# A change to a kernel

A Trainium2 kernel in raw Bass. Each change is traced through the code before it is run; then its result is given, and at the end why.

## The inputs

From the reference program:

~~~python
D_MODEL = 1024
BATCH = 1
SEQ = 1024
DEPTH = 1
DEC_BATCH = 1
DEC_SEQ = 64
PAST_LEN = 256
CHUNK = 64
MIX_WIDTH = D_MODEL
S5_WIDTH = MIX_WIDTH // 2
S5_GROUP = 16
S5_GROUPS = S5_WIDTH // S5_GROUP
S5_STATE = 64
GDN_WIDTH = MIX_WIDTH - S5_WIDTH
GDN_HEAD_DIM = 128
GDN_HEADS = GDN_WIDTH // GDN_HEAD_DIM
CONV_WIDTH = 4
CONV_CH = 3 * GDN_WIDTH
D_FF = -(-8 * D_MODEL // (3 * 256)) * 256
OFF_Q = S5_WIDTH
OFF_K = OFF_Q + GDN_WIDTH
OFF_V = OFF_K + GDN_WIDTH
OFF_Z = OFF_V + GDN_WIDTH
OFF_B = OFF_Z + GDN_WIDTH
OFF_A = OFF_B + GDN_HEADS
IN_COLS = OFF_A + GDN_HEADS
SPLITS = (OFF_Q, OFF_K, OFF_V, OFF_Z, OFF_B, OFF_A)
ALPHA = (2 * DEPTH) ** 0.25
BETA_INIT = (8 * DEPTH) ** -0.25
LN_EPS = 1e-5
RMS_EPS = 1e-6
kernel_name = 'hymba_s5_gdn_deepnorm_adaln_stream_step'
F32 = jnp.float32
~~~

The reference program's inputs, by name, type and shape:

~~~text
x_prompt: float32 [1, 1024, 1024]
x_sample: float32 [1, 64, 1024]
state_s5_re: float32 [1, 1, 32, 64]
state_s5_im: float32 [1, 1, 32, 64]
state_gdn: float32 [1, 1, 4, 128, 128]
cache_gdn_conv: float32 [1, 1, 3, 1536]
c_prompt: float32 [1, 1024]
c_sample: float32 [1, 1024]
w_ada: float32 [1, 1024, 6144]
b_ada: float32 [1, 6144]
w_in: float32 [1, 1024, 2568]
s5_a_re: float32 [1, 32, 64]
s5_a_im: float32 [1, 32, 64]
s5_log_dt: float32 [1, 32]
s5_b_re: float32 [1, 32, 64, 16]
s5_b_im: float32 [1, 32, 64, 16]
s5_c_re: float32 [1, 32, 16, 64]
s5_c_im: float32 [1, 32, 16, 64]
s5_d: float32 [1, 512]
w_s5_glu: float32 [1, 512, 1024]
gdn_conv_w: float32 [1, 4, 1536]
gdn_a_log: float32 [1, 4]
gdn_dt_bias: float32 [1, 4]
gdn_norm_g: float32 [1, 128]
w_out: float32 [1, 1024, 1024]
ln1_g: float32 [1, 1024]
ln1_b: float32 [1, 1024]
w_ffn_up: float32 [1, 1024, 5632]
w_ffn_down: float32 [1, 2816, 1024]
ln2_g: float32 [1, 1024]
ln2_b: float32 [1, 1024]
~~~

## The kernel

This version passes the check below. Parts that the changes do not touch are left out, as marked.

~~~python
import concourse.bass as bass
from concourse import mybir
from contextlib import ExitStack
F32 = mybir.dt.float32
F32R = mybir.dt.float32r
ALU = mybir.AluOpType
ACT = mybir.ActivationFunctionType
P = 128
D_MODEL, SEQ, DEC_SEQ = 1024, 1024, 64
TOK = SEQ + DEC_SEQ
KD = D_MODEL // P
TILES = -(-TOK // P)
# ... lines 13 to 22 left out
HEADS, HD = 4, 128
# ... lines 24 to 28 left out
D_FF = 2816
FB = D_FF // P
# ... lines 31 to 85 left out
def stream_step(nc, I, O, DR):
    ctx = ExitStack()
    with ctx:
        on = {name: ctx.enter_context(nc.semaphore(name)) for name in SIGNALS}
        for name, slots in SIGNALS_OF_SLOTS.items():
            on[name] = [ctx.enter_context(nc.semaphore(f"{name}{n}")) for n in range(slots)]
# ... lines 92 to 95 left out
        def at(name, shape, off, dt=F32):
            n = 4
            for d in shape[1:]:
                n *= d
            t = nc.alloc_sbuf_tensor_at(name, shape, dt, offset=off)
            return t, off + (n + 31) // 32 * 32
# ... lines 102 to 132 left out
        (hT_hi, hT_lo), R2 = seq(R1, ("hT_hi", [P, KD, TOK], F32R), ("hT_lo", [P, KD, TOK], F32R))
        (wraw, whi, wlo), R3 = seq(R2, ("wraw", [P, 2, 1024]), ("whi", [P, 2, 1024], F32R), ("wlo", [P, 2, 1024], F32R))
        (rawrow, convrow, urow, wtap), rows_end = seq(
            R3, ("rawrow", [P, 2, RAWW]), ("convrow", [P, 2, ROWW]), ("urow", [P, STEP, W5]), ("wtap", [P, 2, CONVW]))
# ... lines 137 to 149 left out
        assert endS <= R1 + (R2 - R1) // 2
# ... lines 151 to 154 left out
        assert WO2 == R3 + KD * D_MODEL * 4
# ... lines 156 to 159 left out
        mixT, _ = at("mixT", [P, KD, TOK], R1 + (R2 - R1) // 2)
        (xs, wada, modrow, csil4), _ = seq(
            R3, ("xs", [P, D_MODEL]), ("wada", [P, 4, KD, ADA_N]), ("modrow", [P, 2, ADA_N]), ("csil4", [P, KD, 32]))
        (xnT,), _ = seq(R1, ("xnT", [P, KD, TOK]))
        (hraw,), _ = seq(R1 + (R2 - R1) // 2, ("hraw", [P, KD, TOK]))
        (xall,), _ = seq(R1 + (R2 - R1) // 2, ("xall", [P, PTILES, D_MODEL]))
        (wo_hi, g1r, xt, xn2, hp2, otmp), WO3 = seq(
            R3, ("wo_hi", [P, KD, D_MODEL], F32R), ("g1r", [P, D_MODEL]), ("xt", [P, 2, D_MODEL]),
            ("xn2", [P, 2, D_MODEL]), ("hp2", [P, KD, P]), ("otmp", [P, D_MODEL]))
        assert endD <= WO3
        (sc,), _ = seq(WO3 + KD * D_MODEL * 4, ("sc", [P, 2, 12, HEADS]))
        (wo_raw,), _ = seq(WO3, ("wo_raw", [P, KD, D_MODEL]))
        (wo_lo,), _ = seq(WO3, ("wo_lo", [P, KD, D_MODEL], F32R))
        (wada2,), _ = seq(WO3, ("wada2", [P, 2, KD, ADA_N]))
        (g1s,), _ = seq(base + 5 * P * 4, ("g1s", [P, D_MODEL]))
        (ln1r,), ln1r_end = seq(tables_at, ("ln1r", [P, 2, D_MODEL]))
        assert ln1r_end <= tables_end
        GW, HALF, NC = 3 * P, TOK // 2, TOK // 4
        (Tf, Thi, wraw1, whi1, wlo1), _ = seq(
            R3, ("Tf", [P, 4, 4, HALF]), ("Thi", [P, 4, 4, HALF], F32R), ("wraw1", [P, 2, 1024]), ("whi1", [P, 2, 1024], F32R),
            ("wlo1", [P, 2, 1024], F32R))
        T_AT, X_AT = R3 + 4 * 4 * HALF * 4, R3 + 2 * 4 * 4 * HALF * 4
        (Tlo,), _ = seq(R3, ("Tlo", [P, 4, 4, HALF], F32R))
        (sil0,), _ = seq(tables_at, ("sil0", [P, TOK]))
        (sil1,), _ = seq(base + P * 4, ("sil1", [P, TOK]))
        sil = (sil0, sil1)
        (raw0, sums, rh01, rl01), _ = seq(R2, ("raw0", [P, 2, 1024]), ("sums", [P, 4, 512]),
                                          ("rh01", [P, 2, 512], F32R), ("rl01", [P, 2, 512], F32R))
        (raw1, rh23, rl23), _ = seq(X_AT, ("raw1", [P, 2, 1024]), ("rh23", [P, 2, 512], F32R), ("rl23", [P, 2, 512], F32R))
        (free_hi,), _ = seq(R1, ("free_hi", [P, 4, TOK]))
        (free_lo,), _ = seq(R1 + KD * TOK * 4, ("free_lo", [P, 4, TOK]))
# ... lines 191 to 193 left out
        HROW, QW, QB = TOK * 4, D_MODEL // 2, D_MODEL // 2 * 4
        HI_AT, LO_AT = R1, R1 + KD * HROW
        QUARTER = 4 * HALF * 4
        def piece(name, at_):
            return at(name, [P, QW], at_)[0][:]
        first, second = (lambda at_, k: at_ + k * HROW), (lambda at_, k: at_ + k * HROW + HALF * 4)
        spare = T_AT + 2 * QUARTER
        SUM_AT = tables_at + TOK * 4
        (hsam, rA5), hsam_end = seq(R2, ("hsam", [P, FB, DEC_SEQ]), ("rA5", [P, QW]))
        assert hsam_end <= R2 + 2 * 1024 * 4
        (sums12,), sums_end = seq(SUM_AT, ("sums12", [P, 2, QW]))
        assert sums_end <= R1
        (statp, rstp), stat_end = seq(base + P * 4 + TOK * 4, ("statp", [P, TILES, 16]), ("rstp", [P, TILES, 2]))
        assert stat_end <= base + 6 * P * 4 + 7 * P * 4
        sums34 = free_lo[:, 2:4, HALF:HALF + QW]
        rA = ([piece(f"rA{n}", first(LO_AT, n)) for n in range(4)] + [piece("rA4", spare + 3 * QB), rA5[:], piece("rA6", second(LO_AT, 0)), piece("rA7", spare + 2 * QB)])
        rW = [piece(f"rW{n}", first(HI_AT, n)) for n in range(4)] + [piece(f"rW{4 + n}", R3 + 2 * QUARTER + n * QB) for n in range(4)]
        rX = [at("rX0", [P, 2, QW], spare)[0][:], at("rX1", [P, 2, QW], X_AT + 2 * 1024 * 4)[0][:],
              free_hi[:, 0:2, HALF:HALF + QW], free_hi[:, 2:4, HALF:HALF + QW]]
        slots = []
        for n, at_ in enumerate((R3 + 3 * QUARTER, T_AT + 3 * QUARTER, R3, T_AT, R3 + QUARTER, T_AT + QUARTER)):
            slots.append(at(f"split{n}", [P, 4, QW], at_, F32R)[0])
        (u3acc, _, dtmp, g2r), _ = seq(X_AT, ("u3acc", [P, 4, QW]), ("rX1_room", [P, 2, QW]), ("dtmp", [P, D_MODEL]), ("g2r", [P, 2, D_MODEL]))
        (wsum,), _ = seq(X_AT + 2 * 1024 * 4 + 2 * D_MODEL * 4, ("wsum", [P, 2, D_MODEL]))
        (p1acc, u1acc), _ = seq(R2 + 2 * 1024 * 4, ("p1acc", [P, 4, QW]), ("u1acc", [P, 4, QW]))
        (ln2r,), _ = seq(tables_at, ("ln2r", [P, 2, D_MODEL]))
        accA = [at(f"accA{r}", [P, D_MODEL], HI_AT + (4 + r) * HROW)[0] for r in range(4)]
        accB = [at(f"accB{r}", [P, D_MODEL], LO_AT + (4 + r) * HROW)[0] for r in range(4)]
        (accS,), _ = seq(base + P * 4, ("accS", [P, D_MODEL]))
# ... lines 223 to 225 left out
        def since(name, value):
            return COUNTED_ON[name][1] + count(value)
# ... lines 228 to 266 left out
        def x_tile(t):
            return xall[:, t, :] if t < PTILES else xs[0:DEC_SEQ, :]
# ... lines 269 to 287 left out
        def loads_projection(sp):
# ... lines 289 to 300 left out
            def batch(b):
                for n, j in enumerate(order_of(b)):
                    sp.wait_ge(on["w_lo"], count(b * 4 + (NU + n - 1)))
                    sp.dma_start(wraw[:, n % 2, :].rearrange("p (k n) -> p k n", k=KD), win[:, :, bass.ds(b * P + (j + 1) * 512, P)]).then_inc(on["raw"][n % 2], 16)
                    if n == 1:
# ... lines 306 to 308 left out
                        for s in range(STEP):
                            sp.dma_start(Ud[s * S5_J:(s + 1) * S5_J, :, :], DR["u"][bass.ds(b * GB, GB), :, s, :].rearrange("g j n -> j g n")).then_inc(on["ud"], 16)
# ... lines 311 to 324 left out
        def first_masks(pool):
            g = Steps(pool, on["pool_step"])
            pool.memset(csil4[:], 0.0).then_inc(on["first"], 1)
            g(pool.memset(ident[:], 0.0))
            pool.affine_select(out=ident[:], in_=ident[:], compare_op=ALU.not_equal, fill=1.0, base=0, pattern=[[-1, P]],
                               channel_multiplier=1).then_inc(on["first"], 1)
# ... lines 331 to 607 left out
        def s5_store(sp, b):
            sp.wait_ge(on["s5_gelu"], count(b + 1))
            for t in range(STEP):
                sp.dma_start(DR["y"][bass.ds(b * GB, GB), :, t, :].rearrange("g i w -> i g w"), G[t * S5_J:(t + 1) * S5_J, :, :]).then_inc(on["y_stored"], 16)
# ... lines 612 to 714 left out
        def gates_decay(dve):
# ... lines 716 to 721 left out
            dve.memset(gcol[DEC_SEQ:P, GATE, TILES - 1, :], 0.0).then_inc(on["gate_g"], 1)
# ... lines 723 to 828 left out
        def gdn_loads(sp, rows):
# ... lines 830 to 845 left out
            def decay_rows(t):
                sp.dma_start(drow[:, t % 2, :, :], DR["dec"][t * HEADS:(t + 1) * HEADS, :].unsqueeze(0).to_broadcast([P, HEADS, P])).then_inc(on[f"drow{t % 2}"], 16)
# ... lines 848 to 851 left out
            sp.dma_start(DR["dec"][:, :], decT[0:TILES * HEADS, :]).then_inc(on["dec_st"], 16)
# ... lines 853 to 889 left out
            sp.dma_start(g1s[0:DEC_SEQ, :], mod_row_of(1, G1_AT, DEC_SEQ)).then_inc(on["g1_row"], 16)
            for n in range(2):
                sp.dma_start(ln1r[:, n, :], I["ln_rows"][n:n + 1, :].to_broadcast([P, D_MODEL])).then_inc(on["ln1_rows"], 16)
# ... lines 893 to 896 left out
        def gdn_pe(pe):
# ... lines 898 to 1021 left out
            for t in range(TILES):
                n, more = t + 1, t + 1 < TILES
# ... lines 1024 to 1047 left out
        def gdn_act(act):
# ... lines 1049 to 1120 left out
            for t in range(TILES):
                n, more = t + 1, t + 1 < TILES
# ... lines 1123 to 1216 left out
        def gdn_dve(dve):
# ... lines 1218 to 1308 left out
            for t in range(TILES):
                n, more = t + 1, t + 1 < TILES
# ... lines 1311 to 1414 left out
        def wo_pe(pe, turn_o):
# ... lines 1416 to 1423 left out
            def step(t, s):
# ... lines 1425 to 1427 left out
                for k in range(KD):
                    pe.wait_ge(on["w_lo"], count(R_WO + k + 1))
                    for h in range(2):
                        cols = slice(h * 512, (h + 1) * 512)
# ... lines 1432 to 1548 left out
        def wo_pool(pool):
            pool.wait_ge(on["g1_row"], 32)
            pool.tensor_scalar(g1r[:], g1r[:], 1.0, None, ALU.add).then_inc(on["o_g1"], 1)
            pool.tensor_scalar(g1s[0:DEC_SEQ, :], g1s[0:DEC_SEQ, :], 1.0, None, ALU.add).then_inc(on["o_g1"], 1)
# ... lines 1553 to 1563 left out
        def mod_row_of(stream, at_col, n):
            return DR["mod"][stream:stream + 1, at_col:at_col + D_MODEL].to_broadcast([n, D_MODEL])
        def wo_loads(sp):
# ... lines 1567 to 1569 left out
            def step(t, s):
                n = tile_rows(t)
                sp.wait_ge(on["x1_ready"], since("x1_ready", t + 1))
                sp.dma_start(DR["x1"][tile_cols(t), :], xt[0:n, s, :]).then_inc(on["x1_st"][s], 16)
                sp.wait_ge(on["o_n2"], since("o_n2", t + 1))
                sp.wait_ge(on["x1_st"][s], count((t - s) * 8 + 16))
                if isinstance(t, int) and t >= PTILES - 2:
                    if t == PTILES - 2:
                        sp.dma_start(xt[0:DEC_SEQ, 0, :], I["x_sample"]).then_inc(on["xt"][0], 16)
                else:
                    nxt = bass.ds(t * P + 2 * P, P) if not isinstance(t, int) else slice((t + 2) * P, (t + 3) * P)
                    sp.dma_start(xt[:, s, :], I["x_prompt"][nxt, :]).then_inc(on["xt"][s], 16)
            wo_steps(sp, step)
        wup = I["w_up"].rearrange("(k p) n -> p k n", p=P)
        AHEAD = 4
        KH = FB // 2
        RING = len(slots)
# ... lines 1587 to 1608 stand in the diff
            IN += [("X", HALF_STEP.index(s - X_LATER))] if s - X_LATER in HALF_STEP else []
            IN += [("xB", XB_STEP.index(s))] if s in XB_STEP else []
            IN += [("hsam", 0)] if s == HSAM_STEP else []
            IN += [("g2", G2_STEP.index(s))] if s in G2_STEP else []
            IN += [("xA", XA_STEP.index(s))] if s in XA_STEP else []
            IN += [("xS", 0)] if s == XS_STEP else []
            IN += [("ln2", LN2_STEP.index(s))] if s in LN2_STEP else []
        MIXED = []
        for scaled, added in (("p1", "Bl"), ("u3", "Br"), ("c22", "Ar")):
            MIXED += [(scaled, 0)]
            for r in range(3):
                MIXED += [(scaled, r + 1), (added, r)]
# ... lines 1621 to 1628 left out
        XB, YB, ZB = (0, 1), (6, 7), (2, 5)
        blk = lambda kh, nh: (slice(4 * kh, 4 * kh + 4), slice(nh * HALF, (nh + 1) * HALF))
        TB1, TB3, TB4, TB2 = range(4)
        PRODUCTS = (("a", (0, 0), XB, "b", (0, 0)), ("s", S2, YB, "t", TB2), ("s", S1, ZB, "t", TB1), ("s", S3, YB, "t", TB3),
                    ("a", (0, 1), XB, "b", (1, 0)), ("a", (1, 1), YB, "t", TB4), ("s", S4, ZB, "b", (1, 1)))
# ... lines 1634 to 1636 left out
        tmp = [t[:, k, HALF:TOK] for t in (free_hi, free_lo) for k in range(4)]
        p1, U2, U3, C22, C21, C12 = tmp[0:6]
        chunk = lambda ap, c: ap[:, c * NC:(c + 1) * NC]
        def pairs(e, pair):
            pair(2, 2)
            pair(3, 3)
            with e.Fori(0, (FB - 6) // 4) as q:
                for m in range(4, 8):
                    pair(q * 4 + m, m)
            pair(FB - 2, FB - 2)
            pair(FB - 1, FB - 1)
        def operand(i, n, m):
            kind, at = PRODUCTS[n][0:2]
            if kind == "s":
                return sums[:, at, :]
            return pair_raw[m % 2][:, at[0], at[1] * 512:(at[1] + 1) * 512]
# ... lines 1653 to 1664 left out
            dve.tensor_tensor(ring_lo[slot4(m, n)], operand(i, n, m), ring_hi[slot4(m, n)].bitcast(F32), ALU.subtract).then_inc(on["st_lo"], 1)
        wd_of = lambda w: w.rearrange("(b p) n -> p b n", p=P)
        def ffn_loads(sp):
            def up_load(j):
                sp.dma_start(wraw1[:, j, :].rearrange("p (k n) -> p k n", k=KD),
# ... lines 1670 to 1676 stand in the diff
                    sp.wait_ge(on["st_sum"], since("st_sum", (i - 4) * 4 + 4))
                for j in range(2):
                    at = i * P + j * D_FF
                    cols = slice(at, at + P) if isinstance(i, int) else bass.ds(at, P)
                    sp.dma_start(pair_raw[m % 2][:, j, :].rearrange("p (k n) -> p k n", k=KD), wup[:, :, cols]).then_inc(on[f"st_in{m % 2}"], 16)
# ... lines 1682 to 1689 stand in the diff
                if not (isinstance(i, int) and i == 0):
                    sp.wait_ge(on["t_st"], since("t_st", i * 8))
                sp.dma_start(wsum[:], wd_of(I["w_down"])[:, two_rows(i), :]).then_inc(on["t_in"], 16)
            def wsum_store(i):
                sp.wait_ge(on["t_sum"], since("t_sum", i * 2 + 4))
                sp.dma_start(wd_of(DR["wt"])[:, two_rows(i), :], wsum[:]).then_inc(on["t_st"], 16)
            def sums_store(i):
                sp.wait_ge(on["s_sum"], since("s_sum", i * 2 + 4))
                for n, t in ((0, sums12[:]), (1, sums34)):
                    row = slice(i + n, i + n + 1) if isinstance(i, int) else bass.ds(i + n, 1)
                    sp.dma_start(DR["sums"][:, row, :, :].squeeze(1), t).then_inc(on["s_st"], 16)
            def turn(i, m):
# ... lines 1702 to 1707 left out
                if not (isinstance(i, int) and i + 2 >= FB):
                    pair_load(i + 2, m + 2)
                if isinstance(i, int) and i == FB - 1:
# ... lines 1711 to 1713 left out
                if m % 2 == 0:
                    sums_store(i - 2)
                    wsum_load(i - 2)
            def fetch(key, to, of):
                n = IN_AT[key]
                if n >= 8:
# ... lines 1720 to 1726 stand in the diff
                    return DR["hid"][:, 2 * k, 0:QW]
                if q == Q4:
                    return DR["hid"][:, 2 * k + 1, QW:2 * QW]
                if q == Q2:
                    return DR["hid"][:, 2 * k + 1, 0:QW]
                row, n = {Q5: (0, 0), Q6: (0, 1), Q7: (1, 0), Q3: (1, 1)}[q]
                sp.wait_ge(on["s_st"], since("s_st", 32 * (k + 1)))
                return DR["sums"][:, 2 * k + row, n, :]
            def weights_of(q, k):
                row, half = {Q1: (0, 0), Q2: (1, 0), Q3: (1, 1), Q5: (0, 0), Q7: (0, 1), Q4: (1, 0), Q6: (1, 1)}[q]
                if q in (Q1, Q2, Q3):
                    of = I["w_down"]
                else:
                    of = DR["wt"]
                    sp.wait_ge(on["t_st"], since("t_st", 16 * (k + 1)))
                at_ = (2 * k + row) * P
                return of[at_:at_ + P, half * QW:(half + 1) * QW]
            def load_step(s):
                q, k = divmod(s, KH)
                if s >= len(rA):
                    sp.wait_ge(on["f_lo"], since("f_lo", s - len(rA) + 1))
                fetch(("A", s), raw_a(s), tokens_of(q, k))
                if s >= len(rW):
                    sp.wait_ge(on["d_lo"], since("d_lo", s - len(rW) + 1))
                fetch(("W", s), raw_w(s), weights_of(q, k))
            def load_rows(h):
                if h >= len(rX):
                    sp.wait_ge(on["f_half"], since("f_half", h - len(rX) + 1))
                fetch(("X", h), rX[h % len(rX)], I["w_down"][h * P:(h + 1) * P, :].rearrange("p (e n) -> p e n", e=2))
            def load_x1(key, t, to):
                n = tile_rows(t)
                fetch(key, to[0:n, :], DR["x1"][t * P:t * P + n, :])
# ... lines 1759 to 1763 left out
                sp.dma_start(out, acc_of(p)[0:n, :]).then_inc(on[f"y_st{p % 3}"], 16)
            def down_loads():
                for s in range(STEPS):
                    if s == 0:
# ... lines 1768 to 1776 stand in the diff
                    if s - X_LATER in HALF_STEP:
                        load_rows(HALF_STEP.index(s - X_LATER))
                    if s in XB_STEP:
# ... lines 1780 to 1792 stand in the diff
                    if s == G2_STEP[1]:
                        fetch(("g2", 1), g2r[0:DEC_SEQ, 1, :], mod_row_of(1, G2_AT, DEC_SEQ))
                    if s in XA_STEP:
                        r = XA_STEP.index(s)
                        load_x1(("xA", r), 4 + r, accA[r])
                    if s == XS_STEP:
                        load_x1(("xS", 0), PTILES, accS)
                    if s in LN2_STEP:
                        n = LN2_STEP.index(s)
                        fetch(("ln2", n), ln2r[:, n, :], I["ln_rows"][2 + n:3 + n, :].to_broadcast([P, D_MODEL]))
# ... lines 1803 to 1820 left out
        def ffn_pool(pool):
# ... lines 1822 to 1835 left out
            def row_sums(i):
                done = lambda n: pool.wait_ge(on["t_sum"], since("t_sum", i * 2 + n))
                h0, h1 = slice(0, QW), slice(QW, D_MODEL)
# ... lines 1839 to 1850 left out
            row_sums(FB - 2)
# ... lines 1852 to 1855 left out
        def down_pool(pool):
            h0, h1 = slice(0, QW), slice(QW, D_MODEL)
            def left_of_A(r):
                landed(pool, "xA", r)
                pool.wait_ge(on["mixed"], mixed_at("c21", r))
                pool.tensor_tensor(accA[r][:, h0], accA[r][:, h0], u1acc[:, r, :], ALU.add).then_inc(on["f_add"], 1)
            def rows_of_S():
                n = DEC_SEQ
                landed(pool, "xS", 0)
                pool.wait_ge(on["f_tmp"], 2)
                pool.tensor_tensor(accS[0:n, :], accS[0:n, :], dtmp[0:n, :], ALU.add).then_inc(on["f_add"], 1)
            def right_of_B(r):
                pool.wait_ge(on["p_read"], since("p_read", 16 + r + 1))
                pool.tensor_tensor(accB[r][:, h1], accB[r][:, h1], p1acc[:, r, :], ALU.add).then_inc(on["f_add"], 1)
            def spread(p):
                n = tile_rows(ENDS[p])
                pool.wait_ge(on["f_mv"], since("f_mv", p + 1))
                pool.tensor_scalar(rstp[0:n, p, 0:1], statp[0:n, p, 13:14], LN_EPS / ALPHA ** 2, None, ALU.add).then_inc(on["f_p"], 1)
                pool.wait_ge(on["f_p"], since("f_p", p + 1))
                pool.tensor_tensor(rstp[0:n, p, 0:1], rstp[0:n, p, 0:1], mhalf[0:n, 0:1], ALU.pow).then_inc(on["f_rs"], 1)
            def shifted(p):
                n = tile_rows(ENDS[p])
                pool.wait_ge(on["f_sc"], since("f_sc", PASS2.index(p) + 1))
                pool.wait_ge(on["y_ready"], since("y_ready", p))
                pool.tensor_tensor(acc_of(p)[0:n, :], acc_of(p)[0:n, :], ln2r[0:n, 1, :], ALU.add).then_inc(on["y_ready"], 1)
            for n, c in ((P, 0), (DEC_SEQ, 1)):
                landed(pool, "g2", c)
# ... lines 1883 to 1900 stand in the diff
                if p in PASS2:
                    shifted(p)
        def down_pe(pe):
            def bank_free(q, r):
                n = 4 * q + r
                if n in (2, 3):
                    pe.wait_ge(on["st_sil"], since("st_sil", (FB - 3) * 4 + 2))
                elif n in (4, 5):
                    pe.wait_ge(on["st_u"], since("st_u", (FB - 3) * 10 + 8))
                elif n == 6:
                    pe.wait_ge(on["st_u"], since("st_u", (FB - 2) * 10))
                elif 7 <= n < 11:
                    pe.wait_ge(on["p_kept"], since("p_kept", n - 7 + 1))
                elif n >= 11:
                    pe.wait_ge(on["p_read"], since("p_read", n - 7 - 4 + 1))
            def products(q, k, r):
                s = q * KH + k
                rows = slice(r * P, (r + 1) * P)
                for m, (a, w) in enumerate(((h_hi_of(s), w_hi_of(s)), (h_hi_of(s), w_lo_of(s)), (h_lo_of(s), w_hi_of(s)))):
                    last = pe.matmul(ps[down_bank(q, r)][:], a[:, rows], w, start=(k == 0 and m == 0), stop=(k == KH - 1 and m == 2))
# ... lines 1921 to 1924 left out
            def half_tile(b):
                if b == 0:
                    pe.wait_ge(on["st_u"], since("st_u", (FB - 2) * 10))
                    landed(pe, "hsam", 0)
                landed(pe, "X", b)
                for h in range(2):
                    last = pe.matmul(ps[HALF_BANK][64 * h:64 * h + 64, :], hsam[:, b, :], rX[b % len(rX)][:, h, :], start=(b == 0), stop=(b == FB - 1))
                last.then_inc(on["f_half"], 1)
            for q in range(7):
                for k in range(KH):
                    s = q * KH + k
                    if s in HALF_STEP:
                        half_tile(HALF_STEP.index(s))
                    if s >= LAST:
                        break
                    step_in(s)
                    for r in range(4):
# ... lines 1942 to 1944 left out
                        if k == KH - 1:
                            last.then_inc(on["f_tile"], 1)
                    if k < KH - 1:
                        last.then_inc(on["f_dn"], 1)
            for r in range(4):
                for s in range(LAST, STEPS):
                    if r == 0:
                        step_in(s)
                    last = products(Q2, s - Q2 * KH, r)
                last.then_inc(on["f_tile"], 1)
        def ffn_pe(pe):
            for j in range(2):
                ffn_block(pe, 1, j)
            def pair(i, m):
                first = isinstance(i, int) and i == 2
                u, before = (i - 2) * 10, (i - 3) * 10
                for n, (kind, at, banks, against, b) in enumerate(PRODUCTS):
                    pe.wait_ge(on["st_lo"], since("st_lo", nth(i, n) + 1))
                    if first and against == "t":
                        pe.wait_ge(on["t_f"], since("t_f", {TB2: 9, TB1: 10, TB3: 11, TB4: 12}[b]))
                    for c in range(2):
                        if n == 1 and not first:
                            pe.wait_ge(on["st_u"], since("st_u", before + (7 + c)))
                        if n == 0:
                            if first:
# ... lines 1970 to 1972 left out
                        if n == 2:
                            if first:
# ... lines 1975 to 1980 left out
                        if n == 4:
                            pe.wait_ge(on["st_p1"], since("st_p1", (i - 2) * 2 + (1 + c)))
# ... lines 1983 to 1987 left out
                        for k in range(4):
                            if against == "t":
                                cols = slice(c * NC, (c + 1) * NC)
                                b_hi, b_lo = Thi[:, b, k, cols], Tlo[:, b, k, cols]
                            else:
                                cols = slice(b[1] * HALF + c * NC, b[1] * HALF + (c + 1) * NC)
                                b_hi, b_lo = hT_hi[:, 4 * b[0] + k, cols], hT_lo[:, 4 * b[0] + k, cols]
                            ks = slice(k * P, (k + 1) * P)
# ... lines 1996 to 2001 left out
        def down_hi(act, s):
            q, k = divmod(s, KH)
            if s == 0:
                act.wait_ge(on["st_mm"], since("st_mm", nth(FB - 1, 1) * 2 + 2))
            if s == 2:
# ... lines 2007 to 2014 stand in the diff
            act.activation(h_hi_of(s), raw_a(s), ACT.Copy).then_inc(on["f_hi"], 1)
        def slot_free(e, s):
            q, k = divmod(s, KH)
            if k == KH - 1:
                e.wait_ge(on["f_tile"], since("f_tile", 4 * q + 4))
            else:
                e.wait_ge(on["f_dn"], since("f_dn", q * (KH - 1) + k + 1))
        def down_lo(dve, s):
            dve.wait_ge(on["d_hi"], since("d_hi", s + 1))
            dve.tensor_tensor(w_lo_of(s), raw_w(s), w_hi_of(s).bitcast(F32), ALU.subtract).then_inc(on["d_lo"], 1)
            dve.wait_ge(on["f_hi"], since("f_hi", s + 1))
            dve.tensor_tensor(h_lo_of(s), raw_a(s), h_hi_of(s).bitcast(F32), ALU.subtract).then_inc(on["f_lo"], 1)
# ... lines 2027 to 2033 stand in the diff
                act.wait_ge(on["f_rs"], since("f_rs", p + 1))
                act.wait_ge(on["f_xg"], since("f_xg", p + 1))
                act.activation(acc_of(p)[0:n, :], acc_of(p)[0:n, :], ACT.Copy, scale=rstp[0:n, p, 0:1]).then_inc(on["f_sc"], 1)
            def silu(i, c):
                c0, cw = CH[c]
                act.wait_ge(on["mm"], mm_of(i, 0, c))
                act.activation(sil[i][:, c0:c0 + cw], ps[up_bank(i, 0, c)][:, 0:cw], ACT.Silu).then_inc(on["f_sil"], 1)
# ... lines 2041 to 2059 left out
            def pair(i, m):
                last = isinstance(i, int) and i == FB - 1
# ... lines 2062 to 2067 left out
                if not (isinstance(i, int) and i == 2):
                    act.wait_ge(on["st_u"], since("st_u", (i - 3) * 10 + 8))
                for c in range(2):
                    act.wait_ge(on["st_mm"], since("st_mm", nth(i, 0) * 2 + (c + 1)))
                    act.activation(chunk(p1, c), ps[XB[c]][:, 0:NC], ACT.Copy).then_inc(on["st_p1"], 1)
# ... lines 2073 to 2079 stand in the diff
                    act.wait_ge(on["st_mm"], since("st_mm", nth(i, 4) * 2 + (c + 1)))
                    act.activation(chunk(sil[m % 2], c), ps[XB[c]][:, 0:NC], ACT.Silu).then_inc(on["st_sil"], 1)
                ahead(1)
                ahead(2)
                for c in range(2):
                    act.wait_ge(on["st_u"], since("st_u", (i - 2) * 10 + (9 + c)))
                    act.activation(chunk(sil[m % 2], 2 + c), chunk(C12, c), ACT.Silu).then_inc(on["st_sil"], 1)
                ahead(3)
            pairs(act, pair)
            for s in range(AHEAD, STEPS):
                down_hi(act, s)
                if s == (Q1 + 1) * KH + 3:
                    for r in range(4):
# ... lines 2093 to 2100 stand in the diff
                dve.wait_ge(on["f_sil"], i * 3 + c + 1)
                dve.wait_ge(on["mm"], mm_of(i, 1, c))
                dve.tensor_tensor(sil[i][:, c0:c0 + cw], sil[i][:, c0:c0 + cw], ps[up_bank(i, 1, c)][:, 0:cw], ALU.mult).then_inc(on["f_mul"], 1)
            def whole(n, kh, nh):
                rows, cols = blk(kh, nh)
                dve.tensor_tensor(Tf[:, n, :, :], hT_hi[:, rows, cols].bitcast(F32), hT_lo[:, rows, cols].bitcast(F32), ALU.add).then_inc(on["t_f"], 1)
# ... lines 2107 to 2139 left out
            def token_sums(i):
# ... lines 2141 to 2146 left out
                upper, lower_ = slice(0, QW), slice(QW, 2 * QW)
# ... lines 2148 to 2153 left out
            def pair(i, m):
                last = isinstance(i, int) and i == FB - 1
# ... lines 2156 to 2158 left out
                    else:
                        st_lo(dve, i + 1, m + 1, n)
                def add(out, part, banks, n):
                    for c in range(2):
                        dve.wait_ge(on["st_mm"], since("st_mm", nth(i, n) * 2 + (c + 1)))
# ... lines 2164 to 2173 stand in the diff
                dve.wait_ge(on["st_u"], since("st_u", u + 4))
                add(C22, U3, ZB, 2)
                ahead(0)
                ahead(1)
                add(C21, p1, YB, 5)
                dve.wait_ge(on["st_u"], since("st_u", u + 8))
                dve.wait_ge(on["st_sil"], since("st_sil", (i - 2) * 4 + 2))
                dve.tensor_tensor(sil[m % 2][:, 0:HALF], sil[m % 2][:, 0:HALF], C21, ALU.mult).then_inc(on["st_mul"], 1)
                ahead(2)
                add(C12, U2, ZB, 6)
                ahead(3)
                dve.wait_ge(on["st_sil"], since("st_sil", (i - 2) * 4 + 4))
                dve.tensor_tensor(sil[m % 2][:, HALF:TOK], sil[m % 2][:, HALF:TOK], C22, ALU.mult).then_inc(on["st_mul"], 1)
            pairs(dve, pair)
            token_sums(FB - 2)
            h0, h1 = slice(0, QW), slice(QW, D_MODEL)
# ... lines 2190 to 2192 left out
            def first_u(r):
                dve.wait_ge(on["p_kept"], since("p_kept", r + 1))
                dve.tensor_tensor(u1acc[:, r, :], p1acc[:, r, :], made(Q6, r), ALU.add).then_inc(on["p_read"], 1)
            def third_u(r):
                dve.wait_ge(on["p_read"], since("p_read", r + 1))
                dve.tensor_tensor(u3acc[:, r, :], u1acc[:, r, :], made(Q5, r), ALU.add).then_inc(on["p_read"], 1)
            def seventh(r):
                dve.wait_ge(on["p_read"], since("p_read", 4 + r + 1))
                dve.tensor_tensor(u1acc[:, r, :], u1acc[:, r, :], made(Q7, r), ALU.add)
                dve.tensor_tensor(p1acc[:, r, :], u3acc[:, r, :], made(Q7, r), ALU.add).then_inc(on["p_read"], 1)
            def fourth(r):
                dve.wait_ge(on["p_read"], since("p_read", 8 + r + 1))
                dve.tensor_tensor(u1acc[:, r, :], u1acc[:, r, :], made(Q4, r), ALU.subtract).then_inc(on["p_read"], 1)
            def third(r):
                dve.tensor_tensor(p1acc[:, r, :], made(Q3, r), g2r[:, 0, h1], ALU.mult).then_inc(on["p_read"], 1)
            def gated(name, r):
                if name == "p1":
                    dve.wait_ge(on["f_g2"], since("f_g2", 2))
                    out, of, cols = p1acc, p1acc, h0
                elif name == "u3":
                    dve.wait_ge(on["p_read"], since("p_read", 4 + r + 1))
                    out, of, cols = p1acc, u3acc, h1
                elif name == "c22":
                    dve.wait_ge(on["p_read"], since("p_read", 8 + r + 1))
                    out, of, cols = p1acc, p1acc, h1
                else:
                    dve.wait_ge(on["p_read"], since("p_read", 12 + r + 1))
                    out, of, cols = u1acc, u1acc, h0
                dve.tensor_tensor(out[:, r, :], of[:, r, :], g2r[:, 0, cols], ALU.mult).then_inc(on["mixed"], 1)
            def added(name, r):
                before, acc, cols, key = {"Bl": ("p1", accB, h0, "xB"), "Br": ("u3", accB, h1, "xB"), "Ar": ("c22", accA, h1, "xA")}[name]
                landed(dve, key, r)
                dve.wait_ge(on["mixed"], mixed_at(before, r))
                dve.tensor_tensor(acc[r][:, cols], acc[r][:, cols], p1acc[:, r, :], ALU.add).then_inc(on["mixed"], 1)
            def gated_S():
                n = DEC_SEQ
                dve.wait_ge(on["f_half"], since("f_half", FB))
# ... lines 2230 to 2236 stand in the diff
                for h in range(2):
                    dve.bn_stats(statp[0:n, p, 6 * h:6 * h + 6], acc_of(p)[0:n, h * QW:(h + 1) * QW]).then_inc(on["f_bn"], 1)
                means(p, 2 * (p + 1))
            def means(p, parts):
# ... lines 2241 to 2243 left out
            def centred(p):
                n = tile_rows(ENDS[p])
                landed(dve, "ln2", 0)
                landed(dve, "ln2", 1)
                dve.wait_ge(on["f_mv"], since("f_mv", p + 1))
                dve.scalar_tensor_tensor(out=acc_of(p)[0:n, :], in0=acc_of(p)[0:n, :], scalar=statp[0:n, p, 12:13], in1=ln2r[0:n, 0, :],
                                         op0=ALU.subtract, op1=ALU.mult).then_inc(on["f_xg"], 1)
# ... lines 2251 to 2257 left out
            def stats_A(r):
                dve.wait_ge(on["f_add"], r + 1)
                statistics(r)
            def scale_and_add(n, scaled, sum_):
                if n < 4:
                    gated(scaled, n)
                if n > 0:
                    added(sum_, n - 1)
# ... lines 2266 to 2272 stand in the diff
                    scale_and_add(n - 4, "p1", "Bl")
                elif q == Q7 and 4 <= n < 9:
                    scale_and_add(n - 4, "u3", "Br")
                elif q == Q4 and 4 <= n < 9:
                    scale_and_add(n - 4, "c22", "Ar")
                elif q == Q3 and n in (4, 5):
# ... lines 2279 to 2308 stand in the diff
                dve.tensor_tensor(dtmp[:, part], made(Q2, r), g2r[:, 0, h0], ALU.mult).then_inc(on["p_read"], 1)
                dve.wait_ge(on["p_read"], since("p_read", 20 + r + 1))
                dve.tensor_tensor(accB[r][:, h0], accB[r][:, h0], dtmp[:, part], ALU.add).then_inc(on["t_add"], 1)
                dve.wait_ge(on["t_add"], since("t_add", r + 1))
                dve.bn_stats(statp[:, 5 + r, 0:6], accB[r][:, h0]).then_inc(on["f_bn"], 1)
                means(5 + r, 2 * 5 + 4 + r + 1)
                centred(5 + r)
                if 5 + r not in PASS2:
                    whole_norm(5 + r)
        block = ctx.enter_context(nc.Block())
        @block.sync
        def _(sp):
# ... lines 2321 to 2326 left out
            def y_rows(k):
                sp.dma_start(yraw[:, k, :].rearrange("p (t w) -> p t w", t=STEP), DR["y"][k * GB:(k + 1) * GB].rearrange("g i t w -> (g i) t w")).then_inc(on["y"][k], 16)
# ... lines 2329 to 2333 left out
            glu_piece(1, slice(512, 640), R_GLU - 1)
# ... lines 2335 to 2337 left out
            glu_piece(0, slice(0, P), R_GLU)
# ... lines 2339 to 2344 left out
            rows = DR["rows"].rearrange("a p w -> p a w")
# ... lines 2346 to 2349 left out
        @block.gpsimd
# ... lines 2351 to 2382 left out
        def _(pe):
            pe.wait_ge(on["first"], 2)
# ... lines 2385 to 2428 left out
        def _(act):
            for t in range(TILES + 1):
                if t == 3:
                    act.wait_ge(on["c_in"], 16)
                    act.activation(csil[:], cT[:], ACT.Silu)
                    act.wait_ge(on["first"], 1)
# ... lines 2435 to 2490 left out
            for n in range(NU):
# ... lines 2492 to 2496 left out
                act.dma_start(DR["u"][n * GB:(n + 1) * GB].rearrange("g j s w -> (g j) s w"), urow[:]).then_inc(on["u_stored"], 16)
# ... lines 2498 to 2503 left out
            def row_out(b, j, sl):
                act.dma_start(DR["rows"][bass.ds(b + 4 * j, 1)].rearrange("a p w -> (a p) w"), convrow[:, sl, :]).then_inc(on["row_stored"][sl], 16)
            def batch(b):
                final, late = isinstance(b, int) and b == NB5 - 1, None
                for at, j in enumerate(order_of(b)):
# ... lines 2509 to 2511 left out
                    if j < 3:
# ... lines 2513 to 2523 left out
                        act.wait_ge(on["row_stored"][sl], count(b * 32 + 16 * (at // 2)))
# ... lines 2525 to 2529 left out
                    else:
                        act.wait_ge(on["row_stored"][sl], count(b * 32 + 16 * (at // 2)))
# ... lines 2532 to 2556 left out
        def _(dve):
# ... lines 2558 to 2579 left out
            dve.wait_ge(on["first"], 2)
# ... lines 2581 to 2632 left out
            def batch(b):
                row, final = b * 3, isinstance(b, int) and b == NB5 - 1
                for at, j in enumerate(order_of(b)):
# ... lines 2636 to 2639 left out
                        dve.tensor_copy(wtap[:, sl, :], convw[:, bass.ds(b + 4 * j, 1), :].rearrange("p a c -> p (a c)")).then_inc(on["wtap"], 1)
                    if at == 0 and not (isinstance(b, int) and b == 0):
                        s5_out(dve, b - 1)
                    if at == 1:
                        s5_scan_first(dve, b)
                    if at == (1 if final else 2):
                        s5_scan(dve, b)
                    if at == 3 and final:
                        s5_out(dve, b)
                    if j < 3:
                        dve.wait_ge(on["in_evac"], count(n * 3 + 3))
                        dve.tensor_copy(rawtail[:, bass.ds(b + 4 * j, 1), 0, :].rearrange("p a c -> p (a c)"), rawrow[:, j % 2, SEQ:SEQ + GAP]).then_inc(on["tail"], 1)
                        dve.tensor_copy(rawtail[:, bass.ds(b + 4 * j, 1), 1, :].rearrange("p a c -> p (a c)"), rawrow[:, j % 2, RAWW - GAP:RAWW]).then_inc(on["tail"], 1)
                        if not (final and at == 3):
# ... lines 2654 to 2678 left out
def kernel(**a):
# ... lines 2680 to 2707 left out
    nc = bacc.Bacc("TRN2", target_bir_lowering=False, num_devices=1)
    I = {k: nc.dram_tensor(k, v.shape, F32, kind="ExternalInput").ap() for k, v in arrays.items()}
    outs = {"y_prompt": (SEQ, D_MODEL), "y_sample": (DEC_SEQ, D_MODEL), "s5_states": (P, S5_G, 2),
            "gdn_states": (2, HEADS, HD, HD), "conv_tails": (P, 12, 2, GAP)}
# ... lines 2712 to 2718 stand in the diff
    s5 = r["s5_states"].transpose(2, 1, 0)
    conv = r["conv_tails"].transpose(2, 3, 1, 0).reshape(2, GAP, 3 * 4 * HD)
    gdn = r["gdn_states"]
    return (r["y_prompt"][None], r["y_sample"][None],
            f(s5[0:1, :, 0:S5_P])[None], f(s5[0:1, :, S5_P:])[None], f(gdn[0:1])[None], f(conv[0:1])[None],
            f(s5[1:2, :, 0:S5_P])[None], f(s5[1:2, :, S5_P:])[None], f(gdn[1:2])[None], f(conv[1:2])[None])
~~~

## The check

Each version is built for the chip and then run in the instruction-level simulator with its race detector on. The run must end, and the outputs must be finite and agree with the reference within bounds. A version can fail by a data race, a semaphore race, a deadlock, NaN or inf, wrong values, a read of memory that it has not written, or a refusal by the build. The simulator fills memory that was never written with NaN and refuses most reads of bytes that still belong to an earlier tile. The race detector takes semaphore waits and drains, with what follows from them, as order. Queue order serves between TensorE's matmuls and transposes, except in the row-tile case below; on another engine it does not order a compute instruction's write after an earlier compute instruction's read, whatever the distance. It also counts as data races, when nothing orders them, two engines on one PSUM bank and 32-partition quadrant, reads included; two matmuls from different row tiles of one tiling mode into one bank and quadrant; and two Pool instructions in which different Q7 cores both read or both write the same 16 partitions, the cores being counted from each operand's start partition. A wait on an engine's compute instruction covers its earlier compute instructions. Most reads of SBUF or PSUM bytes last written under another tensor's name are refused, padding included.

## Change 1, to the kernel above

~~~diff
--- before.py
+++ after.py
@@ -1587,22 +1587,24 @@
         ROT = (3, 4, 0, 1, 6, 7, 2)
         HALF_BANK = 5
         ENDS = (4, 5, 6, 7, 8, 0, 1, 2, 3)
-        PASS2 = (0, 1, 2, 3, 4, 6, 7)
+        PASS2 = (0, 1, 2, 3, 4)
         Q1, Q6, Q5, Q7, Q4, Q3, Q2 = range(7)
         STEPS = 7 * KH
-        LAST = STEPS - RING
+        LAST = STEPS - 8
+        more = at("split6", [P, 4, QW], X_AT, F32R)[0], at("split7", [P, 4, QW], R2 + 2 * 1024 * 4 + 4 * QB, F32R)[0]
+        split_of = lambda s: slots[s % RING] if s < LAST else more[s - LAST] if s < LAST + 2 else slots[(s - 2) % RING]
         down_bank = lambda q, r: ROT[(4 * q + r) % 7]
-        w_hi_of = lambda s: slots[s % RING][:, 0, :]
-        w_lo_of = lambda s: slots[s % RING][:, 1, :]
-        h_hi_of = lambda s: slots[s % RING][:, 2, :]
-        h_lo_of = lambda s: slots[s % RING][:, 3, :]
+        w_hi_of = lambda s: split_of(s)[:, 0, :]
+        w_lo_of = lambda s: split_of(s)[:, 1, :]
+        h_hi_of = lambda s: split_of(s)[:, 2, :]
+        h_lo_of = lambda s: split_of(s)[:, 3, :]
         raw_a = lambda s: rA[s % len(rA)]
         raw_w = lambda s: rW[s % len(rW)]
-        HALF_STEP = [q * KH + k for q in (Q6, Q5, Q7, Q4) for k in (1, 3, 5, 7, 9) + ((10,) if q in (Q6, Q5) else ())]
+        HALF_STEP = list(range(Q4 * KH, (Q3 + 1) * KH))
         assert len(HALF_STEP) == FB
-        X_LATER = 4
-        HSAM_STEP, G2_STEP, XS_STEP, LN2_STEP = 11, (13, 14), 40, (42, 44)
-        XB_STEP, XA_STEP = (8, 9, 10, 12), (26, 28, 30, 32)
+        X_LATER = 6
+        HSAM_STEP, G2_STEP, XS_STEP, LN2_STEP = 36, (19, 20), 40, (33, 35)
+        XB_STEP, XA_STEP = (14, 16, 18, 21), (26, 28, 30, 32)
         IN = []
         for s in range(STEPS):
             IN += [("A", s), ("W", s)]
@@ -1670,7 +1672,8 @@
                              wup[:, :, P + j * D_FF:2 * P + j * D_FF]).then_inc(on["raw"][slot_of(j)], 16)
             def first_store(i):
                 sp.wait_ge(on["f_mul"], since("f_mul", i * 3 + 3))
-                sp.dma_start(DR["hid"][:, i, :], sil[i][:]).then_inc(on[f"hid_st{i}"], 16)
+                sp.dma_start(DR["hid"][:, i, :], sil[i][:, 0:SEQ]).then_inc(on[f"hid_st{i}"], 16)
+                sp.dma_start(DR["hs"][:, i, :], sil[i][:, SEQ:TOK]).then_inc(on[f"hid_st{i}"], 16)
             def pair_load(i, m):
                 if not (isinstance(i, int) and i < 4):
                     sp.wait_ge(on["st_lo"], since("st_lo", nth(i - 2, 5) + 1))
@@ -1682,8 +1685,10 @@
             def store(i, m, half):
                 sp.wait_ge(on["st_mul"], since("st_mul", (i - 2) * 2 + (half + 1)))
                 at = slice(i, i + 1) if isinstance(i, int) else bass.ds(i, 1)
-                cols = slice(half * HALF, (half + 1) * HALF)
+                cols = slice(HALF, SEQ) if half else slice(0, HALF)
                 sp.dma_start(DR["hid"][:, at, cols], sil[m % 2][:, cols].unsqueeze(1)).then_inc(on[f"hid_st{m % 2}"], 16)
+                if half:
+                    sp.dma_start(DR["hs"][:, at, :], sil[m % 2][:, SEQ:TOK].unsqueeze(1)).then_inc(on[f"hid_st{m % 2}"], 16)
             def two_rows(i):
                 return slice(i, i + 2) if isinstance(i, int) else bass.ds(i, 2)
             def wsum_load(i):
@@ -1720,7 +1725,7 @@
                     sp.wait_ge(on[f"dn_in{n % 8}"], since(f"dn_in{n % 8}", 16 * (n // 8)))
                 sp.dma_start(to, of).then_inc(on[f"dn_in{n % 8}"], 16)
             def kept(block):
-                sp.wait_ge(on[f"hid_st{block % 2}"], since(f"hid_st{block % 2}", 16 + 32 * (block // 2)))
+                sp.wait_ge(on[f"hid_st{block % 2}"], since(f"hid_st{block % 2}", 32 + 48 * (block // 2)))
             def tokens_of(q, k):
                 if q == Q1:
                     kept(2 * k)
@@ -1768,9 +1773,9 @@
                         sp.wait_ge(on["st_mm"], since("st_mm", nth(FB - 1, 0) * 2 + 2))
                     if s == 4:
                         sp.wait_ge(on["st_mm"], since("st_mm", nth(FB - 1, 5) * 2 + 2))
+                    if s == 8:
                         store(FB - 1, FB - 1, 0)
-                        wsum_load(FB - 2)
-                    if s == 8:
+                    if s == 12:
                         store(FB - 1, FB - 1, 1)
                         sp.wait_ge(on["st_mm"], since("st_mm", nth(FB, 0) * 2))
                     load_step(s)
@@ -1780,13 +1785,15 @@
                         r = XB_STEP.index(s)
                         load_x1(("xB", r), r, accB[r])
                     if s == 9:
+                        wsum_load(FB - 2)
+                    if s == 13:
                         sums_store(FB - 2)
-                    if s == 10:
+                    if s == 15:
                         wsum_store(FB - 2)
                     if s == HSAM_STEP:
                         kept(FB - 2)
                         kept(FB - 1)
-                        fetch(("hsam", 0), hsam[:], DR["hid"][:, :, SEQ:TOK])
+                        fetch(("hsam", 0), hsam[:], DR["hs"][:, :, :])
                     if s == G2_STEP[0]:
                         sp.wait_ge(on["t_st"], since("t_st", 16 * KH))
                         fetch(("g2", 0), g2r[:, 0, :], mod_row_of(0, G2_AT, P))
@@ -1883,18 +1890,18 @@
                 pool.tensor_scalar(g2r[0:n, c, :], g2r[0:n, c, :], 1.0, 1.0 / ALPHA, ALU.add, ALU.mult).then_inc(on["f_g2"], 1)
             for r in range(4):
                 left_of_A(r)
-            rows_of_S()
             spread(0)
             spread(1)
             shifted(0)
             spread(2)
             shifted(1)
+            spread(3)
+            shifted(2)
             for r in range(4):
                 right_of_B(r)
-            spread(3)
-            shifted(2)
+            rows_of_S()
+            shifted(3)
             spread(4)
-            shifted(3)
             shifted(4)
             for p in range(5, TILES):
                 spread(p)
@@ -2007,8 +2014,12 @@
                 act.wait_ge(on["st_mm"], since("st_mm", nth(FB - 1, 2) * 2 + 2))
             if s == 4:
                 act.wait_ge(on["st_mm"], since("st_mm", nth(FB - 1, 3) * 2 + 2))
-            if s >= RING:
-                slot_free(act, s - RING)
+            if s == LAST:
+                act.wait_ge(on["p_read"], since("p_read", 12))
+            elif s == LAST + 1:
+                act.wait_ge(on["f_add"], 4)
+            elif s >= RING:
+                slot_free(act, s - (RING if s < LAST else RING + 2))
             landed(act, "W", s)
             act.activation(w_hi_of(s), raw_w(s), ACT.Copy).then_inc(on["d_hi"], 1)
             landed(act, "A", s)
@@ -2027,7 +2038,7 @@
         def keep_first(act, r):
             act.wait_ge(on["f_tile"], since("f_tile", 4 * Q1 + r + 1))
             act.activation(p1acc[:, r, :], ps[down_bank(Q1, r)][:], ACT.Copy).then_inc(on["p_kept"], 1)
-        SCALED_AT = (66, 68, 70, 72, 74)
+        SCALED_AT = (64, 66, 68, 69, 74)
         def ffn_act(act):
             def scaled(p):
                 n = tile_rows(ENDS[p])
@@ -2073,7 +2084,7 @@
                 st_hi(act, i, m, 5)
                 st_hi(act, i, m, 6)
                 ahead(0)
-                act.wait_ge(on[f"hid_st{m % 2}"], since(f"hid_st{m % 2}", (i - m % 2) * 16 - 16))
+                act.wait_ge(on[f"hid_st{m % 2}"], since(f"hid_st{m % 2}", (i - m % 2) * 24 - 16))
                 if m % 2 == 0:
                     act.wait_ge(on["s_sum"], since("s_sum", i * 2))
                 for c in range(2):
@@ -2093,8 +2104,6 @@
                         keep_first(act, r)
                 if s in SCALED_AT:
                     scaled(SCALED_AT.index(s))
-            for p in (6, 7):
-                scaled(p)
         def ffn_dve(dve):
             def multiply(i, c):
                 c0, cw = CH[c]
@@ -2164,10 +2173,10 @@
                         dve.tensor_tensor(chunk(out, c), chunk(part, c), ps[banks[c]][:, 0:NC], ALU.add).then_inc(on["st_u"], 1)
                 u = (i - 2) * 10
                 st_lo(dve, i, m, 4)
+                dve.wait_ge(on["st_p1"], since("st_p1", (i - 2) * 2 + 2))
+                add(U2, p1, YB, 1)
                 if m % 2 == 0:
                     token_sums(i - 2)
-                dve.wait_ge(on["st_p1"], since("st_p1", (i - 2) * 2 + 2))
-                add(U2, p1, YB, 1)
                 st_lo(dve, i, m, 5)
                 st_lo(dve, i, m, 6)
                 add(U3, p1, YB, 3)
@@ -2230,7 +2239,7 @@
                 for h, cols in enumerate((h0, h1)):
                     dve.tensor_tensor(dtmp[0:n, cols], ps[HALF_BANK][64 * h:64 * h + 64, :], g2r[0:n, 1, cols], ALU.mult).then_inc(on["f_tmp"], 1)
             def stats_S():
-                dve.wait_ge(on["f_add"], 5)
+                dve.wait_ge(on["f_add"], 9)
                 statistics(4)
             def statistics(p):
                 n = tile_rows(ENDS[p])
@@ -2266,7 +2275,7 @@
             for s in range(AHEAD, STEPS):
                 down_lo(dve, s)
                 q, n = divmod(s, KH)
-                if n == 3 and q > Q6:
+                if (n == 3 and Q6 < q < Q2) or s == Q2 * KH + 2:
                     for r in range(4):
                         (first_u, third_u, seventh, fourth, third)[q - Q5](r)
                 elif q == Q5 and 4 <= n < 9:
@@ -2279,30 +2288,29 @@
                     gated("c21", 2 * n - 8)
                     gated("c21", 2 * n - 7)
                 elif s == Q3 * KH + 6:
-                    gated_S()
+                    stats_A(0)
                 elif s == Q3 * KH + 7:
-                    stats_A(0)
+                    centred(0)
                 elif s == Q3 * KH + 8:
                     stats_A(1)
                 elif s == Q3 * KH + 9:
-                    centred(0)
+                    centred(1)
                 elif s == Q3 * KH + 10:
                     stats_A(2)
                 elif s == Q2 * KH:
-                    centred(1)
+                    centred(2)
+                    stats_A(3)
                 elif s == Q2 * KH + 1:
-                    stats_A(3)
-                elif s == Q2 * KH + 2:
-                    centred(2)
-                elif s == Q2 * KH + 4:
                     centred(3)
+                elif s == Q2 * KH + 3:
+                    gated_S()
                 elif s == Q2 * KH + 5:
                     stats_S()
                 elif s == Q2 * KH + 6:
                     centred(4)
                 if s > Q2 * KH + 6:
                     r = s - Q2 * KH - 7
-                    dve.wait_ge(on["f_add"], 5 + r + 1)
+                    dve.wait_ge(on["f_add"], 4 + r + 1)
                     dve.bn_stats(statp[:, 5 + r, 6:12], accB[r][:, h1]).then_inc(on["f_bn"], 1)
             for r in range(4):
                 part = slice((r % 2) * QW, (r % 2 + 1) * QW)
@@ -2712,7 +2720,7 @@
     O = {k: nc.dram_tensor(k, v, F32, kind="ExternalOutput").ap() for k, v in outs.items()}
     DR = {k: nc.dram_tensor(k, v, F32, kind="Internal").ap() for k, v in {
         "u": (S5_G, S5_J, STEP, W5), "y": (S5_G, S5_J, STEP, W5), "rows": (16, P, ROWW),
-        "mod": (2, 6 * D_MODEL), "dec": (TILES * HEADS, P), "hid": (P, FB, TOK), "x1": (TOK, D_MODEL),
+        "mod": (2, 6 * D_MODEL), "dec": (TILES * HEADS, P), "hid": (P, FB, SEQ), "hs": (P, FB, DEC_SEQ), "x1": (TOK, D_MODEL),
         "sums": (P, FB, 2, D_MODEL // 2), "wt": (D_FF, D_MODEL)}.items()}
     stream_step(nc, I, O, DR)
     r = run_bass_kernel_spmd(nc, [arrays], core_ids=[0]).results[0]
~~~

### Trace

1. The diff, in order.
- Constants: `PASS2` loses 6 and 7. `LAST` goes from 71 to 69 (STEPS=77, RING=6). `split6` is placed at X_AT and `split7` at R2+8192+4·QB, with `split_of` selecting. `HALF_STEP` becomes 44..65, `X_LATER` 6, and the side-load steps move.
- `first_store`/`store`/`kept`: the sample columns go to DRAM `hs`; hid_st counts change.
- `down_loads`: `store(FB-1, FB-1, 0)` moves from s=4 to 8, the second half and the `nth(FB, 0)*2` wait from 8 to 12, `wsum_load` to 9, `sums_store` to 13, `wsum_store` to 15. hsam reads `hs`.
- `down_pool`: `rows_of_S` comes after `right_of_B`; spread/shifted are reordered.
- `down_hi`: special waits at steps 69 and 70; slot_free distance 8 afterwards.
- `SCALED_AT` changes and the trailing `scaled` for 6, 7 is dropped. Act's hid_st wait uses 24.
- DVE: `token_sums` moves after `add(U2…)`; `stats_S` waits 9; the down-step schedule is shifted; the B rows wait `4 + r + 1`.
- DRAM `hid` narrows and `hs` is added.

2. Do split6/split7 collide with live data? QB=2048, so split6 covers X_AT..X_AT+8192, exactly `u3acc`; split7 is exactly `u1acc`, after p1acc's 8192 bytes. Readers of u3acc are `gated("u3")` at Q7 n=4.. and `seventh` at Q4 n=3, whose increments bring p_read to 12 (first_u 4, third_u 4, seventh 4). Act at 69 waits for 12, and DVE's earlier gated reads are covered by it. u1acc's last readers are the four `left_of_A` on Pool; act at 70 waits f_add 4, and those are Pool's first four f_add increments. Both placements are ordered.

3. Slot reuse at 71..76: `(s-2) % 6` gives 3,4,5,0,1,2. Their previous tenants are steps 63..68, and `slot_free(act, s - 8)` names 63..68. Steps 66..68 run in the main PE loop before `if s >= LAST: break` and increment f_dn to 61..63. Step 65 waits f_tile 24. The eight held steps occupy eight distinct buffers.

4. hid_st counts. Blocks 0, 1: two DMAs, 32. Each later block: 16+16+16=48. `kept(b)` = 32+48·(b//2) fits. Act at i=2: 2·24−16=32; at i=4: 80=32+48; at i=20: 464=32+48·9. All match. Columns: half 0 is 0:544, half 1 is 544:1024, sample 1024:1088 (64). Shapes agree with `hid` and `hs`.

5. X loads: X h is issued at sp step 50+h and used at PE step 44+h. Sp step 50+h needs f_lo through step 42+h, which needs PE step 36+h. Reuse waits for half_tile(h−4), at PE step 40+h. There is no cycle. `IN` order (A, W, X, xB, hsam, g2, xA, xS, ln2) equals the issue order.

6. Tail order. Act scaled(0..4) at 64, 66, 68, 69, 74 need DVE centred at 62, 64, 66, 67, 72, each behind the act step. Pool: shifted(2) needs act 68; right_of_B needs `third` at DVE 68; rows_of_S needs `gated_S` at DVE 69; stats_S at DVE 71 waits f_add 9=4+4+1. The B rows wait 5..8, the right_of_B increments. No deadlock appears here.

7. Moved waits in `down_loads`. At old s=4 the sequence was: wait st_mm product 5 of pair 21, then `store(FB - 1, FB - 1, 0)`, whose first line waits `st_mul` ≥ (21−2)·2+1=39, then loads 4 to 7. The new sequence reaches that st_mul wait only at s=8. Which bytes do loads 4..7 overwrite?
- rW4..7 lie at R3+2·QUARTER, and rA4, rA7 at spare: T index 2 (`TB4`), whose last use is product 5, covered by st_mm at s=4.
- rA5 lies at R2+5632, in raw0, the other pair's raw buffer.
- rA6 is `piece("rA6", second(LO_AT, 0))`, starting at LO_AT + HALF·4 for 2048 bytes.

8. What else lives at rA6? `free_lo` starts at R1+KD·TOK·4=LO_AT; `tmp[4]` is `free_lo[:, 0, HALF:TOK]`, and `p1, U2, U3, C22, C21, C12 = tmp[0:6]` makes it C21. So rA6 overlaps C21 in 512 of its 544 columns.

9. C21 users in pair 21 on DVE: `add(C21, p1, YB, 5)` writes it after st_mm for product 5, then `dve.tensor_tensor(sil[m % 2][:, 0:HALF], sil[m % 2][:, 0:HALF], C21, ALU.mult)` reads it and raises st_mul to 39. Both come after the very matmuls that sp waits for at s=4.

10. Does anything else hold load 6 back?
- `load_step(6)`: f_lo and d_lo waits start at s=8 (len 8).
- `tokens_of(Q1, 6)` calls `kept(12)`, a store finished long before pair 21.
- `weights_of` for Q1 waits nothing.
- `fetch`: key A6 is n=12 and waits dn_in4 for n=4 (the A2 load), a DMA only.
- Sp waits at s=0 and s=4 are on PE (st_mm); PE finishing product 5 says nothing of the DVE add that consumes it.

11. Could the hidden lines of `turn` for i=FB−1 wait for st_mul 39 before down_loads? DVE's pair runs `ahead(0)`, `ahead(1)` before `add(C21…)`. With the main down_lo loop starting at AHEAD=4, the last pair's `ahead` must be `down_lo(0..3)`, which needs raw loads 0..3 from down_loads. Such a wait would block sp against DVE, so it cannot stand there. The old ordering came from the moved store alone.

12. The moved `nth(FB, 0)*2` wait guards the xB loads into hT_lo rows 4..7; these moved to 14 and later, after s=12. Loads 8..11 reuse rA0..3 and rW0..3, gated by f_lo/d_lo.

13. `token_sums` after `add(U2, …)` stays in the same DVE queue; its body is mostly left out and nothing printed contradicts it.

14. Weighing: the split buffers, counts and schedule hold. The rA6 DMA write against DVE's write and read of C21 lost its only order when the store went from s=4 to s=8. Overwritten data could also give wrong values or a refused read, but that depends on timing, whereas the missing order holds on every schedule. The forecast is a data race in SBUF between the step 6 load and DVE's pair 21 work.

Verdict before the run: it fails with a data race (chance of passing: 6 in 100).

### Result

The version failed with a data race.

~~~text
RaceCondition: Single-core race (core 0)
WRITE(free_lo_188) without proper synchronization with prior op WRITE(rA6_199) that updates wtap to 44, but this WRITE only waited on wtap >= 12. The prior op is SDMA packets on HWDGE queue of SP (qSPDynamicHW) engines 0,1,2,3,4,5,6,7,8,9,10,11,12,13,14,15 (#383 on engine 0).
Prior Instruction I-1058 :  SP DMACopy wait:S[wtap]>=28 out=[dt.float32@rA6_199_set:[[512, 128], [1, 512]]] in=[dt.float32@hid_set+12288:[[22528, 128], [1, 512]]] queue=qSPDynamicHW mode=Copy oob_is_err=True cce_op=AluOpType.bypass single_packet=False ant_dge_precooked=True  update:S[wtap]+=16
Current Instruction I-16913 : DVE TensorTensor wait:S[st_mm]>=277 out=[dt.float32@free_lo_188_set+544:[[4352, 128], [1, 272]]] in=[dt.float32@free_hi_187_set+544:[[4352, 128], [1, 272]], dt.float32@bank6_set:[[512, 128], [1, 272]]] op=AluOpType.add  update:S[s5_gelu]++1
~~~

## Trying a fix

Steps 7 to 10 found this fault: `hid_set+12288` is block 12 of 1024 columns, so the prior write is the step 6 load into `rA6`; the DVE write at `free_lo` +544, waiting `st_mm` >= 277, is chunk 0 of `add(C21, p1, YB, 5)` in pair 21.

~~~diff
--- before.py
+++ after.py
@@ -1774,4 +1774,6 @@
                     if s == 4:
                         sp.wait_ge(on["st_mm"], since("st_mm", nth(FB - 1, 5) * 2 + 2))
+                    if s == 6:
+                        sp.wait_ge(on["st_mul"], since("st_mul", (FB - 3) * 2 + 1))
                     if s == 8:
                         store(FB - 1, FB - 1, 0)
~~~

The wait for `st_mul` 39 puts load 6 after the DVE write and read of C21. Before that multiply, DVE needs at most raw loads 0 and 1, already issued, and the kernel before the change waited for the same count at step 4, so no cycle should arise. The store stays at step 8. The remaining risk is a second fault hidden by this one, in the moved side loads, the reordered `token_sums` or the rescheduled tail; none shows in the printed lines. Chance of passing: 82 in 100.

The patched version passed the check.

The pass confirms that the wait for `st_mul` 39 orders load 6 after the DVE work on C21, and that no second fault fails the check; the patched version was not run on a chip. The patch cures the fault and keeps the store at step 8. It gives up issuing loads 6 and 7 before that count. Moving the store to `s == 6` would supply the same wait. That DVE needs only raw loads 0 and 1 was a guess at the left-out `ahead`.

## Why change 1 failed

The rule is the check's: only semaphore waits and drains, with what follows from them, order a DMA against DVE. Before the change, the first line of `store(FB - 1, FB - 1, 0)` gave that order at step 4, ahead of load 6.

A chip could be harmed too: the engines run in parallel and synchronise only through semaphores, as the Trainium skill's architecture page states, so the load or C21 can be overwritten.

The trace in hindsight. The forecast was right, with the right cause. Steps 7 to 10 decided it and hold. The message agrees: the load waits for 28 and raises to 44, 16 above, as a lane holding only A2 and A6 from 12 would. Step 11 rested on left-out lines of `turn` and of DVE's `ahead`, arguing from `AHEAD`; the reported race settles that no hidden wait ordered the pair. Step 13 rested on the left-out body of `token_sums`; the patched version's pass clears it for the check only. The trace named no second fault, and the patched version showed none.

To carry over. When a DMA store is moved later in an issuing queue, list the waits that move with it and check every load now issued ahead of it for bytes that only those waits protected. A wait on the matmul that feeds an engine's add does not order a load against that add.
